# A change to a kernel

A Trainium2 kernel in raw Bass. Each change is traced through the code before it is run; then its result is given, and at the end why.

## The inputs

From the reference program:

~~~python
D_MODEL = 1024
BATCH = 1
SEQ = 256
DEPTH = 2
F_WIDTH = D_MODEL
F_GROUP_DIM = 128
F_GROUPS = F_WIDTH // F_GROUP_DIM
RET_HEADS = 4
RET_DK = D_MODEL // RET_HEADS
RET_DV = D_MODEL // RET_HEADS
RET_QK = RET_HEADS * RET_DK
RET_V = RET_HEADS * RET_DV
CHUNK = 128
ROPE_BASE = 10000.0
DECAY_OFFSET_FWD = 0.0
DECAY_OFFSET_BWD = 0.5
D_FF = 2816
CONV_WIDTH = 3
N_MOD = 6
EPS = 1e-6
IN_SIZES = (F_WIDTH, RET_QK, RET_QK, RET_V, RET_V, D_MODEL, D_MODEL)
D_IN = F_WIDTH + 2 * RET_QK + 2 * RET_V + 2 * D_MODEL
GRID_W = 64
CTX_LEN = 256
POOL_WINDOWS = (2, 4, 8, 16)
POOL_GROUPS = 4
POOL_GROUP_DIM = D_MODEL // 16
POOL_WIDTH = POOL_GROUPS * POOL_GROUP_DIM
SGU_CHUNK = 128
SGU_HEADS = 4
SGU_HEAD_DIM = D_MODEL // 16
SGU_WIDTH = SGU_HEADS * SGU_HEAD_DIM
NA_HEAD_DIM = 64
NA_HEADS = D_MODEL // 128
NA_WIDTH = NA_HEADS * NA_HEAD_DIM
NA_KH = 8
NA_KW = 16
ROPE_THETA = 10000.0
N_BRANCH = 3
D_FF_2 = 4 * D_MODEL
P_END = POOL_WIDTH
U_END = P_END + SGU_WIDTH
def setup_inputs(seed=0):
    out = dict(first_inputs(seed))
    for name, value in second_inputs(seed + 1).items():
        if name != "x":
            out[name + "_2"] = value
    return out
def setup_inputs(seed=0):
    import zlib
    import numpy as np
    out = dict(_drawn_inputs(seed))
    spreads = {}
    factors = {'norm1_g': 7.263,
     'norm2_g': 5.8,
     'conv_b': 6.13,
     'final_g': 7.514,
     'ctx_2': 21.432,
     'pool_scale_2': 2.693,
     'na_rpb_2': 61.472,
     'c_ctx_2': 8.0,
     'norm1_g_2': 3.673,
     'norm2_g_2': 4.448,
     'sgu_b_2': 5.993}
    for name, (base, spread) in spreads.items():
        noise = np.random.default_rng([zlib.crc32(name.encode()), seed]).standard_normal(out[name].shape)
        drawn = base * np.exp(spread * noise) if base else spread * noise
        out[name] = jnp.asarray(drawn.astype(out[name].dtype))
    for name, factor in factors.items():
        out[name] = (out[name] * factor).astype(out[name].dtype)
    return out
~~~

## The kernel

This version passes the check below. Parts that the changes do not touch are left out, as marked.

~~~python
from contextlib import ExitStack
import numpy as np
import concourse.bass as bass
from concourse import mybir
F32 = mybir.dt.float32
F32R = mybir.dt.float32r
ALU = mybir.AluOpType
ACT = mybir.ActivationFunctionType
AX_X = mybir.AxisListType.X
P = 128
D = 1024
DC = D // P
S = 256
T2 = 2 * S
COLS = 512
KC = 2
UNIT = KC * COLS
D_FF = 2816
FC = D_FF // P
D_FF2 = 4096
EPS = 1e-6
HEADS1, DK1 = 4, 256
HEADS2, DK2 = 8, 64
GRID_W, NA_KW, NA_KH = 64, 16, 8
N_MOD = 6
MODC = N_MOD * DC
NS = 5
NR = 4
MASKED = -1.0e30
PAIRS = HEADS2 // 2
BEHIND_SCORES = [["gp0"], ["gs0"], ["gp1"], ["gs1", "so1"]]
BEHIND_TRANSPOSES = [["po0"], ["so0"], ["po1"], ["ga0"]]
def layer_steps(layer):
    if layer < 2:
        s = [("n1", 0, 1)]
        s += [("in", 16, 8), ("F1", 0, 4)]
        s += [("k0", 4, 4), ("k1", 4, 4), ("F2", 0, 4), ("v0", 4, 2), ("v1", 4, 2)]
        s += [("af0", 4, 4), ("S0", 0, 1), ("S1", 0, 1), ("af1", 4, 4), ("V0", 0, 1), ("V1", 0, 1)]
        s += [("S2", 0, 1), ("S3", 0, 1), ("wf0", 4, 4), ("V2", 0, 1), ("V3", 0, 1), ("wf1", 4, 4)]
        s += [("R0", 0, 1), ("R1", 0, 1), ("g0", 4, 4)]
        s += [("g1", 4, 4), ("ar0", 4, 4), ("ar1", 4, 4), ("wr0", 4, 4), ("wr1", 4, 4)]
        s += [("wo0", 4, 4), ("wo1", 4, 4), ("n2", 0, 1)]
        s += [(f"up{b}", 4, 4) for b in range(FC // 2)] + [("dn0", FC // 2, 4), ("dn1", FC // 2, 4)]
        if layer == 1:
            s += [("nf", 0, 1)]
        return s
    s = [("c1", 0, 1), ("n1", 0, 1)] if layer == 2 else [("n1", 0, 1), ("c1", 0, 1)]
    s += [("pu", 4, 4), ("vs", 4 // 2, 4 if layer == 2 else 2), ("q", 4, 4)]
    s += [("k", 4, 4), ("rq0", 0, 1), ("rq1", 0, 1), ("rk0", 0, 1), ("rk1", 0, 1), ("v", 4, 4)]
    s += [("pool", 0, 2), ("mix", 0, 2)]
    ctx = layer == 2
    def fill(names):
        return [(n, 4 if n[0] == "g" else 1, 4) for n in names]
    for p in range(PAIRS):
        heads = (2 * p, 2 * p + 1)
        s += [(f"X{h}{tag}", 0, 1) for tag in "ab" for h in heads] + ([(f"C{h}", 0, 1) for h in heads] if ctx else [])
        s += fill(BEHIND_SCORES[p])
        s += [(f"T{h}{tag}", 0, 1) for tag in "ab" for h in heads] + ([(f"U{h}", 0, 1) for h in heads] if ctx else [])
        s += fill(BEHIND_TRANSPOSES[p]) + [(f"O{p}", 0, 1)]
    s += fill(["ga1"])
    s += [("ao0", 2, 4), ("ao1", 2, 4), ("wo0", 4, 4), ("wo1", 4, 4), ("n2", 0, 1)]
    s += [("c2", 0, 1)] if ctx else []
    for half in range(2):
        s += [(f"f{b}", 4, 4) for b in range(4 * half, 4 * half + 4)]
        s += [(f"d{half}0", 8, 4), (f"d{half}1", 8, 4)]
    if layer == 3:
        s += [("nf", 0, 1)]
# ... lines 68 to 75 stand in the diff
def mod_vectors(layer, j):
    if layer < 2:
        return (0,)
    return (1, 2) if layer == 2 or j < 4 else (1,)
EARLY = 64
def done_value(n):
    return n + 1
class Plan:
    def __init__(self):
        self.step, self.stream = {}, []
        steps = [(layer,) + x for layer in range(4) for x in layer_steps(layer)]
        first, unit = {}, 0
        for layer, name, units, groups in steps:
            first[layer, name] = unit
            unit += units
        self.units = unit
        self.schedule(first)
        self.index, self.free_at = [], []
        unit = partial = group = 0
        for layer, name, units, groups in steps:
            self.step[layer, name] = (unit, units, group, groups)
            for i in range(units):
                if (layer, name) == (0, "in") and i % 4 == 0:
                    self.stream += [("mod", 0, q + i // 2) for q in (0, 1, DC, DC + 1)]
                if unit + i in self.ahead:
                    self.stream.append(("mod",) + self.ahead[unit + i])
                self.index.append(len(self.stream))
                self.stream.append(("weights", layer, name, i))
                if i == units - 1:
                    self.free_at.append(("group", group + groups - 1))
                elif name == "in" and i >= units - 4:
                    self.free_at.append(("group", group + 2 * (i - units + 4) + 1))
                else:
                    partial += 1
                    self.free_at.append(("used", partial))
            unit += units
            group += groups
    def schedule(self, first):
        self.ahead = {}
        behind_norm = {first[key] + NR - i for key in first if key[1] in ("in", "up0", "pu", "f0") for i in (1, 2)}
        at = 0
        for layer, name, offset, rate, blocks in SCHEDULE:
            at = max(at, first[layer, name] + offset)
            for n, (target, j) in enumerate(blocks):
                while any(at + rate * part in behind_norm for part in range(4)):
                    at += 1
                for part in range(4):
                    self.ahead[at + rate * part] = (target, 4 * j + part)
                end = at + 3 * rate
                at += 4 * rate
                need = (first[target, "n1"] if j < 4 else first[target, "n2"] if j < 10 else first[target, "dn0" if target < 2 else "d00"])
                if j in (4, 5):
                    need = first[target, "wo0"]
                assert end + NR < need - 1, (target, j, end, need)
PLAN = Plan()
COLUMNS = {}
def _columns():
    at = 0
    def add(name, n):
        nonlocal at
        COLUMNS[name] = at
        at += n
    for layer in range(4):
        add(f"n1_{layer}", DC)
        add(f"n2_{layer}", DC)
        add(f"bmod_{layer}", MODC)
    for layer in range(2):
        add(f"convw_{layer}", 3 * 2 * FC)
        add(f"convb_{layer}", 2 * FC)
    for layer in range(2, 4):
        add(f"pscale_{layer}", 2)
    add("final1", DC)
    add("final2", DC)
    return at
NCOL = _columns()
def program(nc, t):
    with ExitStack() as ctx:
        where = [nc.sbuf_base]
        def sb(name, shape, dt=F32, at=None):
            size = int(np.prod(shape[1:])) * 4
# ... lines 156 to 179 left out
        cvec = sb("cvec", [P, 2, D])
# ... lines 181 to 186 left out
        KB = 1024
# ... lines 188 to 216 left out
        g1 = sb("g1", [P, DC, S], F32, ph + 40 * KB)
# ... lines 218 to 262 left out
        s = {n: sem(n) for n in (
            "loaded", "idle", "y_added", "x_loaded", "ctx_loaded", "c_in", "early", "x_rest", "dftg_in", "rope1_in", "dfts_in", "decay_in", "loaded2", "small2", "bias_in",
            "c_ready", "const_ready", "sq_ready", "sq_used", "sq_added",
# ... lines 266 to 283 left out
        def _(sp):
            sp.dma_start(cvec[:, 0, :], t["cvec"][0]).then_inc(s["c_in"], 16)
# ... lines 286 to 319 left out
            for v in range(2):
                sp.dma_start(cvec[:, v, :], t["cvec"][1 + v]).then_inc(s["c_in"], 16)
# ... lines 322 to 347 left out
        def _(pe):
# ... lines 349 to 570 left out
            for L in range(2):
# ... lines 572 to 657 left out
                for name in ("g1", "ar0", "ar1"):
# ... lines 659 to 662 left out
                feature_block(L, "wo1", hh, hl, S, nothing)
# ... lines 664 to 668 left out
                feature_block(L, "dn0", u_hi[L], u_lo[L], S, lambda i: pe.wait_ge(s["uu_ready"], L * (FC // 2) + i + 1))
                feature_block(L, "dn1", u_hi[L], u_lo[L], S, nothing,
                              before={4: lambda: norm_sums(2, "c1")} if L == 1 else None)
            for L in (2, 3):
# ... lines 673 to 813 left out
                if L == 2:
                    split_units(L, "wo1", h_hi[L], h_lo[L], 0, hooks={(1, 1, 0): lambda: norm_sums(2, "n2")})
                else:
                    feature_block(L, "wo1", h_hi[L], h_lo[L], T, nothing)
# ... lines 818 to 836 left out
        def _(act):
# ... lines 838 to 883 left out
                A(std[:, tokens_of(name)], bank_of(g)[:, 0:S], ACT.Sqrt, bias=eps[:, :]).then_inc(taken[g % 8], 1)
            def highs(layer, name, behind=()):
                base, v, tok = HREADY[layer, name], half_of(name), tokens_of(name)
                shift = 0 if name[1] == "1" else 3 * DC
                for c in range(DC):
                    act.wait_ge(s["t_ready"], base + c + 1)
                    A(h_hi[layer][:, c, tok], tt[:, c % 4, tok], ACT.Identity,
                      bias=MOD[:, layer % 2, v, shift + c:shift + c + 1]).then_inc(s["hhi_ready"], 1)
                    if c in behind:
                        advance(1)
            def norm(layer, name, ready, n=0):
                advance(n - 3)
                squares(layer, name, ready, range(DC // 2))
                advance(2)
                squares(layer, name, ready, range(DC // 2, DC))
                advance(1)
                root(layer, name)
                if name != "nf":
                    highs(layer, name)
            def first_norm(ready):
                def first_units(n):
                    for _ in range(n):
                        make_hi(split[0])
                        split[0] += 1
                squares(0, "n1", ready, range(DC))
                root(0, "n1")
                for c in range(DC):
                    if c % KC == 0:
                        first_units(3 if c else 0)
                        first_units(1)
                    act.wait_ge(s["t_ready"], c + 1)
                    A(h_hi[0][:, c, 0:S], tt[:, c % 4, 0:S], ACT.Identity, bias=MOD[:, 0, 0, c:c + 1]).then_inc(s["hhi_ready"], 1)
                first_units(3)
                used[0] = 12
            act.wait_ge(s["const_ready"], 4)
            A(idle[0:1, 15:16], ones[0:1, 0:1], ACT.Silu).then_inc(s["idle"], 1)
            act.wait_ge(s["c_in"], 16)
            A(cvec[:, 0, :], cvec[:, 0, :], ACT.Silu).then_inc(s["c_ready"], 1)
            for L in range(2):
                if L == 0:
                    first_norm(lambda c: act.wait_ge(s["x_loaded" if c < DC // 2 else "x_rest"], 16))
                    act.wait_ge(s["loaded"], 16)
                else:
                    norm(L, "n1", lambda c: wait_taken(act, grp(0, f"dn{c // 4}", c % 4)), n=FC // 2)
                    advance(12)
                g0 = grp(L, "in")
                for n in range(DC):
                    wait_filled(act, g0 + n)
                    if n < 4:
                        ins = A(uf[:, n % 2, n // 2 * COLS:(n // 2 + 1) * COLS], bank_of(g0 + n)[:, :], ACT.Copy)
                    else:
                        ins = A(q1[:, 2 * n - 8:2 * n - 6, :], bank_of(g0 + n)[:, :].rearrange("p (c t) -> p c t", c=2), ACT.Copy)
                    ins.then_inc(taken[(g0 + n) % 8], 1)
                    if n % 2:
                        advance(1)
                each(L, "F1", lambda n, b: A(AB[:, 2 * n:2 * n + 2, :], b[:, :].rearrange("p (c k) -> p c k", c=2), ACT.Copy))
                for nb in range(2):
                    each(L, f"k{nb}", lambda n, b: A(k1[:, 4 * nb + n, :], b[:, 0:S], ACT.Copy))
                for cc in range(DC // 2):
                    g = grp(L, "F2", cc)
                    wait_filled(act, g)
                    A(h_hi[L][:, 2 * cc:2 * cc + 2, S:T2], bank_of(g)[:, :].rearrange("p (c t) -> p c t", c=2),
                      ACT.Copy).then_inc(s["fhi_ready"], 1)
                for nb in range(2):
                    def with_sums(n, b, nb=nb):
                        for e in range(2):
                            at = slice((2 * nb + e) * DK1, (2 * nb + e + 1) * DK1)
                            ins = A(v1[:, n, at], b[:, e * DK1:(e + 1) * DK1], ACT.Copy, accum_out=vsum[:, nb, n, e:e + 1])
                        return ins
                    each(L, f"v{nb}", with_sums)
                each(L, "af0", lambda n, b: A(y1[:, n, :], b[:, 0:S], ACT.Sigmoid))
                each(L, "af1", lambda n, b: A(y1[:, 4 + n, :], b[:, 0:S], ACT.Sigmoid))
                def head_out(h):
                    g = grp(L, f"V{h}")
                    wait_filled(act, g)
                    out = bank_of(g)[:, :].rearrange("p (c t) -> p c t", c=2)
                    A(sq2[:, h // 2, 2 * (h % 2):2 * (h % 2) + 2, :], out, ACT.Square).then_inc(s["sq2_ready"], 1)
                    A(q1[:, 2 * h:2 * h + 2, :], out, ACT.Copy).then_inc(taken[g % 8], 1)
                head_out(0)
                head_out(1)
# ... lines 964 to 969 stand in the diff
                    wait_filled(act, g)
                    A(std2[:, hp, :, :], bank_of(g)[:, :].rearrange("p (i t) -> p i t", i=2), ACT.Sqrt,
                      bias=eps[:, :]).then_inc(taken[g % 8], 1)
                def gate_sigmoid(nb):
                    g0 = most_of(L, f"g{nb}")
                    for n in range(4):
                        wait_filled(act, g0 + n)
                        A(g1[:, 4 * nb + n, :], bank_of(g0 + n)[:, 0:S], ACT.Sigmoid).then_inc(s["g_sig"], 1)
# ... lines 978 to 987 stand in the diff
                    each(L, f"ar{hp}", lambda n, b: A(k1[:, 4 * hp + n, :], b[:, 0:S], ACT.Sigmoid))
                for nb in range(2):
                    advance(4)
                    act.wait_ge(s["m_ready"], 2 * L + nb + 1)
                    A(h_hi[L][:, 4 * nb:4 * nb + 4, 0:S], y1[:, 4 * nb:4 * nb + 4, :], ACT.Copy).then_inc(s["mhi_ready"], 1)
                norm(L, "n2", lambda c: wait_taken(act, grp(L, f"wo{c // 4}", c % 4)), n=8)
                def gelu(b):
                    wait_taken(act, grp(L, f"up{b}", 1))
                    A(conv[:, b % 2, 0:2, :], conv[:, b % 2, 0:2, :], ACT.Gelu).then_inc(s["gelu_ready"], 1)
                def hidden_hi(b):
                    act.wait_ge(s["u_ready"], L * (FC // 2) + b + 1)
                    A(u_hi[L][:, 2 * b:2 * b + 2, :], conv[:, b % 2, 2:4, :], ACT.Copy).then_inc(s["uhi_ready"], 1)
                for b in range(FC // 2):
                    it = L * (FC // 2) + b
                    advance(2)
                    if b:
                        gelu(b - 1)
                    advance(1)
                    if b:
                        hidden_hi(b - 1)
                    for n in range(4):
                        g = grp(L, f"up{b}", n)
                        ch = 2 * b + n if n < 2 else FC + 2 * b + n - 2
                        wait_filled(act, g)
                        if n == 0 and b >= 2:
                            act.wait_ge(s["uu_ready"], it - 1)
                        A(conv[:, b % 2, n, :], bank_of(g)[:, 0:S], ACT.Identity,
                          bias=col(f"convb_{L}", ch), scale=col(f"convw_{L}", 2 * FC + ch)).then_inc(s["lin_ready"], 1)
                    advance(1)
                advance(2)
                gelu(FC // 2 - 1)
                advance(1)
                hidden_hi(FC // 2 - 1)
                advance(FC // 2 - 6)
                if L == 1:
                    act.wait_ge(s["ctx_loaded"], 16)
                    act.wait_ge(s["uu_ready"], FC)
                    squares(2, "c1", lambda c: None, range(DC))
                advance(3)
                if L == 1:
                    advance(2)
                    root(2, "c1")
                    highs(2, "c1", behind=(1, 3, 5))
                    norm(1, "nf", lambda c: wait_taken(act, grp(1, f"dn{c // 4}", c % 4)), n=FC // 2 - 5)
            for L in (2, 3):
                with_ctx = L == 2
                T = T2 if with_ctx else S
                if L == 2:
                    squares(2, "n1", lambda c: act.wait_ge(s["xf_ready"], c + 1), range(DC))
                    root(2, "n1")
                    highs(2, "n1")
                    most_of(2, "pu")
                else:
                    def added(c):
                        if c < 4:
                            wait_taken(act, grp(2, "d10", c))
                        else:
                            wait_taken(act, grp(2, "d11", (c - 4) // 2))
                    squares(3, "n1", added, range(DC))
                    root(3, "n1")
                    squares(3, "c1", lambda c: wait_taken(act, grp(2, "d10", c)), range(DC // 2))
                    highs(3, "n1", behind=(1, 3, 5))
                    advance(1)
                    squares(3, "c1", lambda c: wait_taken(act, grp(2, "d11", c // 2)), range(DC // 2, DC))
                    advance(2)
                    root(3, "c1")
                    advance(1)
                g0 = grp(L, "pu")
                for n in range(4):
                    wait_filled(act, g0 + n)
                    if n < 2:
                        act.wait_ge(s["pad_ready"], L - 1)
                        ins = A(pp[:, n, 0:T // S, 8:8 + S], bank_of(g0 + n)[:, 0:T].rearrange("p (s t) -> p s t", t=S), ACT.Copy)
                    else:
                        ins = A(u2[:, n - 2, 0:T], bank_of(g0 + n)[:, 0:T], ACT.Copy)
                    ins.then_inc(taken[(g0 + n) % 8], 1)
                if L == 2:
                    advance(1)
                    advance(2)
                else:
# ... lines 1068 to 1164 left out
                if L == 2:
                    def added(c):
                        if c < 4:
                            wait_taken(act, grp(2, "wo0", c))
                        else:
                            wait_taken(act, grp(2, "wo1", (c - 4) // 2))
# ... lines 1171 to 1175 left out
                    squares(2, "c2", lambda c: wait_taken(act, grp(2, "wo1", c // 2)), range(DC // 2, DC))
# ... lines 1177 to 1207 left out
        def _(dve):
# ... lines 1209 to 1237 left out
            def modulation(n, layer, q):
# ... lines 1239 to 1241 left out
                dve.wait_ge(s["c_ready"], 1 if layer < 2 else 1 + vecs)
                w = stage[:, n % NS, :]
                if vecs == 2:
                    for k in range(2):
# ... lines 1246 to 1248 left out
                        do(V.scalar_tensor_tensor(rstd[:, :], stage[:, n % NS, half], 1.0, cvec[:, 0, half], ALU.mult, ALU.mult,
                                                  accum_out=total))
                    settle()
                do(V.scalar_tensor_tensor(w, w, 1.0, cvec[:, vecs - 1, :], ALU.mult, ALU.mult,
# ... lines 1253 to 1363 left out
            def residual(layer, name, nb, gate, T, start=0):
                g0, nu = PLAN.step[layer, name][2], PLAN.step[layer, name][1]
                before_norm = name in ("wo1", "dn1", "d11")
# ... lines 1367 to 1386 left out
            for L in range(2):
# ... lines 1388 to 1446 left out
                def silu_gate(nb):
                    g0 = most_of(L, f"g{nb}")
                    for n in range(4):
                        dve.wait_ge(s["g_sig"], DC * L + 4 * nb + n + 1)
                        take(V.tensor_tensor(g1[:, 4 * nb + n, :], bank_of(g0 + n)[:, 0:S], g1[:, 4 * nb + n, :], ALU.mult), g0 + n)
# ... lines 1452 to 1456 left out
                for name in ("ar0", "ar1"):
# ... lines 1458 to 1493 left out
                residual(L, "dn0", 0, 5, S)
# ... lines 1495 to 1500 left out
            for L in (2, 3):
# ... lines 1502 to 1660 left out
                if L == 2:
                    residual_half(2, "wo1", 2, 0)
                    norm(2, "n2", behind=(3, 5, 6), at_six=lambda: residual_half(2, "wo1", 2, 1))
                    advance(1)
                    norm(2, "c2")
                else:
                    residual(L, "wo1", 1, 2, T)
# ... lines 1668 to 1694 left out
        def _(pool):
# ... lines 1696 to 1714 left out
            for L in range(2):
# ... lines 1716 to 1734 left out
                for hp in range(2):
# ... lines 1736 to 1743 left out
                    G.tensor_tensor(qh, qh, g1[:, 4 * hp:4 * hp + 4, :], ALU.mult).then_inc(s["yn_ready"], 1)
# ... lines 1745 to 1948 left out
def layouts(inputs):
# ... lines 1950 to 1974 left out
    cvec = np.stack([np.broadcast_to(a[name].reshape(1, D), (P, D)) for name in ("c", "c_2", "c_ctx_2")])
    out = dict(stream=stream, cols=cols, cvec=np.ascontiguousarray(cvec),
# ... lines 1977 to 1993 left out
~~~

## The check

Each version is built for the chip and then run in the instruction-level simulator with its race detector on. The run must end, and the outputs must be finite and agree with the reference within bounds. A version can fail by a data race, a semaphore race, a deadlock, NaN or inf, wrong values, a read of memory that it has not written, or a refusal by the build. The simulator fills memory that was never written with NaN and refuses most reads of bytes that still belong to an earlier tile.

## Change 1, to the kernel above

~~~diff
--- before.py
+++ after.py
@@ -68,8 +68,8 @@
     return s
 SCHEDULE = [
     (0, "k0", 0, 2, [(0, j) for j in range(4, 12)]), (0, "up0", 1, 3, [(1, j) for j in range(4)]),
-    (0, "dn0", 4, 1, [(1, 4), (1, 5)]), (1, "in", 5, 2, [(1, j) for j in range(6, 12)]),
-    (1, "ar1", 0, 4, [(2, 0), (2, 1)]), (1, "up3", 0, 6, [(2, 2)]), (1, "dn0", 0, 3, [(2, 3)]),
+    (0, "dn0", 4, 1, [(1, 4), (1, 5), (1, 6)]), (1, "in", 5, 2, [(1, j) for j in range(7, 12)]),
+    (1, "g1", 0, 3, [(2, 0), (2, 1)]), (1, "wo1", 0, 4, [(2, 2)]), (1, "up9", 0, 3, [(2, 3)]),
     (2, "q", 0, 1, [(2, j) for j in range(4, 11)]), (2, "f1", 0, 1, [(2, 11)] + [(3, j) for j in range(8)]),
     (3, "v", 0, 2, [(3, 8), (3, 9), (3, 10), (3, 11)]),
 ]
@@ -964,6 +964,10 @@
                 advance(4)
                 head_out(2)
                 head_out(3)
+                if L == 1:
+                    for v in range(2):
+                        act.wait_ge(s["c_in"], 16 * (v + 2))
+                        A(cvec[:, v, :], cvec[:, v, :], ACT.Silu).then_inc(s["c_ready"], 1)
                 advance(4)
                 for hp in range(2):
                     g = grp(L, f"R{hp}")
@@ -978,10 +982,6 @@
                     advance(1)
                 gate_sigmoid(0)
                 gate_sigmoid(1)
-                if L == 1:
-                    for v in range(2):
-                        act.wait_ge(s["c_in"], 16 * (v + 2))
-                        A(cvec[:, v, :], cvec[:, v, :], ACT.Silu).then_inc(s["c_ready"], 1)
                 for hp in range(2):
                     act.wait_ge(s["yn_ready"], 2 * L + hp + 1)
                     A(r_hi[:, 4 * hp:4 * hp + 4, :], q1[:, 4 * hp:4 * hp + 4, :], ACT.Copy).then_inc(s["rhi_ready"], 1)
~~~

### Trace

1. Hunks, in order.
 - SCHEDULE: `(1, 6)` joins the group at `(0, "dn0", 4, 1)`, and `(1, "in", 5, 2)` keeps j = 7..11. Blocks (2,0) and (2,1) start at `(1, "g1")` with rate 3, (2,2) at `(1, "wo1")` with rate 4, and (2,3) at `(1, "up9")` with rate 3. This touches the stream order, the `stage` slots, MOD, and the time `cvec` is needed.
 - ACT, after `head_out(3)`: the two Silus on `cvec[:, v, :]` are added, with waits on `c_in` for 32 and 48 and `c_ready` incremented to 2 and 3.
 - ACT, after `gate_sigmoid(1)`: the same block is removed.

2. Unit positions. FC = 22. Within a layer below 2: in 0, k0 16, k1 20, v0 24, v1 28, af0 32, af1 36, wf0 40, wf1 44, g0 48, g1 52, ar0 56, ar1 60, wr0 64, wr1 68, wo0 72, wo1 76, up0 80, dn0 124, dn1 135, end 146. Layer 1 begins at 146 and layer 2 at 292. The forbidden `behind_norm` slots nearby are 82, 83, 148, 149, 228, 229, 294 and 295.

3. Do the asserts hold?
 - Layer 0: starts 16, 24, ..., 72, then `at` = 80. Its ends 22 and 30 are below wo0 at 72. Blocks j = 6..9 end at 38 to 62, below 80.
 - (1,0..3): 81, 84, 87, 90, ..., 126, none forbidden. 126 + 4 < 145, and `at` = 129.
 - (1,4..6): 129 to 140, needing 218 and 226.
 - (1,7..11): 151, 159, 167, 175, 183, last part at 189, `at` = 191. All are below 226.
 - (2,0), (2,1): 198, 201, ..., 219, `at` = 222. (2,2): 222, 226, 230, 234, avoiding 228 and 229. (2,3): 226 + 36 = 262 to 271, and 271 + 4 < 291.
 
 The keys of `ahead` stay distinct and every block is present once, and the ends above satisfy the build's assert.

4. Does DVE scratch `rstd` meet a norm? The two-vector modulation writes `rstd[:, :]`. Around n2 of layer 1 the new parts lie at 222, 226, 230 and 234. The old entry, ar1 at 206 with rate 4, put (2,1) on exactly those positions. The new early parts, 198 to 204, fall in the gate steps, where the printed head statistics use `std2`. The remaining `rstd` users there are left out.

5. MOD reuse: layer 2 writes half `layer % 2` = 0. Layer 0's last use is the dn gate, before unit 146, well ahead of 198. Part (1,6) writes half 1, which layer 0 does not read. No overlap appears.

6. Is `c_ready` high enough in time? `dve.wait_ge(s["c_ready"], 1 if layer < 2 else 1 + vecs)` asks for 3 at the part before unit 198. On ACT, `used[0] = 12` with 16 splits gives a lead of four. If af1 closes at 186, the printed `advance(4)` covers wf0, so the Silus run with 190 used and units below 194 split. Unit 198 is split only after them. DVE therefore waits on an instruction ahead of any ACT split that needs 198.

7. Could the earlier ACT wait on `c_in` close a cycle through SP? Five slots (`NS = 5`) let SP issue units 194..197 and the first layer 2 part while ACT stands at 194. Every layer 1 part lies at 189 or earlier, so DVE can finish with the old `cvec` without any split ACT still owes. In the old schedule the last part sat at 197, past the 194 where ACT stands at the earlier Silu place. The SP lines that place and guard the reload (286 to 319) are left out; a reload placed beyond unit 198 would hang, and nothing printed puts it there.

8. Is the in-place Silu ordered against layer 1 modulation reads? All 96 parts of layers 0 and 1 still precede every layer 2 part, so a guard by part count keeps its value. ACT reads `cvec` behind `c_in`. The DMA overwrites the same rows, so it needs that same guard. The wait values 32 and 48 moved with the code.

9. Neighbours of the move: at the old place only the Silus and their own `c_in` waits leave, and the `yn_ready` wait stays. At the new place V2 and V3 are already evacuated by `head_out`, so PE is not held on those banks. The PE work that ACT delays comes later in order. Silu on SBUF fp32 is legal as before.

10. Weighing: no certain fault was found. The riskiest change is the earlier `c_in` wait, against the unseen reload position in SP. The finish of layer 1 parts at 189 and the layer 2 start at 198 match the new place. The forecast is a pass, with deadlock as the main alternative.

Verdict before the run: it passes the check (chance of passing: 76 in 100).

### Result

The version failed with a semaphore race.

~~~text
SemaphoreRace: Activation (I-16902) waits for semaphore $129 c_in >= 32, which can be met by SP (I-327) (incremented it to 32) and also by SP (I-328) (incremented it to 48): on hardware the wait may pass after either.
~~~

## Trying a fix

The message names ACT's wait for `c_in` >= 32, the v = 0 pass of `act.wait_ge(s["c_in"], 16 * (v + 2))`. SP's I-327 and I-328 are the two `cvec` reloads, which bring `c_in` from 16 to 32 and then 48. The printed SP loop has no wait between them. Each DMA adds its 16 in shares from engines that finish independently, so shares of the second can fill the count while row 0 is still landing. The increment to 48 is ordered neither after the wait nor after the increment to 32. The move to just after `head_out(3)` exposed this, likely by reaching the wait before both reloads were known complete. A repair can count both DMAs before the first Silu. Waiting for 48 does so without another semaphore or an SP wait.

~~~diff
--- before.py
+++ after.py
@@ -966,6 +966,6 @@
                 head_out(3)
                 if L == 1:
+                    act.wait_ge(s["c_in"], 48)
                     for v in range(2):
-                        act.wait_ge(s["c_in"], 16 * (v + 2))
                         A(cvec[:, v, :], cvec[:, v, :], ACT.Silu).then_inc(s["c_ready"], 1)
                 advance(4)
~~~

The total on `c_in` is 16 + 16 + 16 = 48, so the new wait needs every increment and leaves none uncounted. Both Silus follow it, and `c_ready` still reaches 2 and 3. SP issues the reloads back to back, so waiting for the second adds no printed dependency that could close a cycle. What remains is the left-out guard of the reload, or a hazard in the new schedule that the race hid. A pass is more likely. Chance of passing: 86 in 100.

The patched version passed the check.

The pass confirms that one wait for 48, the total of the printed loads, removes the race and brings no deadlock; the patched version was not run on a chip. The patch cures the fault and keeps the new schedule and place. It gives up only starting the Silu of row 0 while row 1 is still loading. That the old place came after both reloads was a guess at left-out lines.

## Why change 1 failed

The deciding rule is in the Trainium skill's DMA page: when two DMAs in flight share a semaphore, the later one's early completions can fill the earlier one's count, and only the full total proves that the data landed. By that page, on a chip the Silu of `cvec[:, 0, :]` could read partly stale rows (not run). Likely the `wait_filled` and `advance` calls before the old place protected these lines.

The trace in hindsight. Step 8 went wrong, and steps 7 and 9 stopped short. Step 7 asked only whether the earlier `c_in` wait could close a cycle. Step 8 relied on "ACT reads `cvec` behind `c_in`" and on "The wait values 32 and 48 moved with the code", without asking which increments can make 32. Step 9 listed what leaves the old place, but not what ACT had already waited for there: the R banks, the gate banks and the splits in `advance` between the two positions.

The printed SP loop and the intermediate target in the ACT loop were enough to raise the race before the run. The schedule arithmetic in steps 2, 3 and 6 holds, as do the 96 parts of step 8. The closing step named deadlock as the main alternative and no race.

To carry over. When a wait on a DMA semaphore is added or moved, list every DMA that can be in flight on that semaphore at the new place. If two are, and the increment that the wait does not count is ordered neither after the wait nor after the increments it counts, only the total of both makes the count prove that either has landed.
